# A change to a kernel

A Trainium2 kernel in Tile. Each change is traced through the code before it is run; then its result is given, and at the end why.

## The inputs

From the reference program:

~~~python
D_MODEL = 1024
BATCH = 1
SEQ = 1024
DEPTH = 1
N_MEM = 256
Q_BLOCK = 128
RMS_EPS = 1e-6
NEG_INF = -1e30
ROPE_THETA = 10000.0
POS_OFFSET_MAX = 1024
DIFF_HEADS = 8
DIFF_HALF_DIM = 32
DIFF_V_DIM = 2 * DIFF_HALF_DIM
DIFF_QK_WIDTH = DIFF_HEADS * 2 * DIFF_HALF_DIM
DIFF_WIDTH = DIFF_HEADS * DIFF_V_DIM
MLA_HEADS = 8
MLA_Q_RANK = 256
MLA_KV_RANK = 128
MLA_NOPE_DIM = 64
MLA_ROPE_DIM = 32
MLA_QK_DIM = MLA_NOPE_DIM + MLA_ROPE_DIM
MLA_V_DIM = 64
MLA_WIDTH = MLA_HEADS * MLA_V_DIM
MIX_WIDTH = DIFF_WIDTH + MLA_WIDTH
IN_SPLITS = (DIFF_QK_WIDTH,
             2 * DIFF_QK_WIDTH,
             2 * DIFF_QK_WIDTH + DIFF_WIDTH,
             2 * DIFF_QK_WIDTH + DIFF_WIDTH + MLA_Q_RANK,
             2 * DIFF_QK_WIDTH + DIFF_WIDTH + MLA_Q_RANK + MLA_KV_RANK)
IN_PROJ_WIDTH = IN_SPLITS[-1] + MLA_ROPE_DIM
MEM_HEADS = 4
MEM_HEAD_DIM = 128
MEM_WIDTH = MEM_HEADS * MEM_HEAD_DIM
N_GROUPS = 4
EXPERTS_PER_GROUP = 8
N_EXPERTS = N_GROUPS * EXPERTS_PER_GROUP
def setup_inputs(seed=0):
    out = dict(first_inputs(seed))
    for name, value in second_inputs(seed + 1).items():
        if name != "x":
            out[name + "_2"] = value
    return out
def setup_inputs(seed=0):
    import zlib
    import numpy as np
    out = dict(_drawn_inputs(seed))
    spreads = {}
    factors = {'diff_lambda_k2': 7.369,
     'norm_cross_g': 5.804,
     'norm_mem_g': 4.333,
     'b_group_router': 11.488,
     'b_expert_router': 3.342,
     'fox_q_gain_2': 7.179,
     'fox_k_gain_2': 8.0,
     'mlstm_i_bias_2': 200.0,
     'mlstm_h_gain_2': 4.057,
     'swa_q_gain_2': 8.0,
     'swa_k_gain_2': 8.0,
     'swa_sinks_2': 200.0,
     'rel_bias_2': 3.206}
    for name, (base, spread) in spreads.items():
        noise = np.random.default_rng([zlib.crc32(name.encode()), seed]).standard_normal(out[name].shape)
        drawn = base * np.exp(spread * noise) if base else spread * noise
        out[name] = jnp.asarray(drawn.astype(out[name].dtype))
    for name, factor in factors.items():
        out[name] = (out[name] * factor).astype(out[name].dtype)
    return out
~~~

## The kernel

This version passes the check below. Parts that the changes do not touch are left out, as marked.

~~~python
import math
from fractions import Fraction
from contextlib import ExitStack
import numpy as np
import concourse.bass as bass
import concourse.tile as tile
from concourse import mybir
from concourse._compat import with_exitstack
F32 = mybir.dt.float32
F32R = mybir.dt.float32r
I32 = mybir.dt.int32
U32 = mybir.dt.uint32
AF = mybir.ActivationFunctionType
OP = mybir.AluOpType
# ... lines 15 to 17 left out
P = 128
S = 1024
# ... lines 20 to 33 left out
def _gain_cols():
    col = 0
    for name, width in (
        ("norm_mix_g", 8), ("norm_cross_g", 8), ("norm_mem_g", 8), ("norm_ffn_g", 8),
# ... lines 38 to 46 left out
class K:
    def __init__(self, ctx, tc, a, out):
# ... lines 49 to 52 left out
        self.cp = ep(tc.tile_pool(name="cp", bufs=1))
        self.wp = ep(tc.tile_pool(name="wp", bufs=2))
        self.dp = ep(tc.tile_pool(name="dram", bufs=1, space=DRAM))
        self.pp = ep(tc.tile_pool(name="pp", bufs=2, space=PSUM))
# ... lines 57 to 60 left out
    def t(self, pool, shape, dt=F32, tag=None, bufs=None):
        return pool.tile(shape, dt, name=self.nm(tag), tag=tag, bufs=bufs)
    def ps(self, tag="mm", shape=(P, 512), bufs=None):
        return self.pp.tile(list(shape), F32, name=self.nm(tag), tag=tag, bufs=2)
    def hi(self, out, x):
        self.nc.scalar.copy(out, x)
    def lo(self, out, x, h, eng=None):
        (eng or self.nc.vector).tensor_tensor(out, x, h.bitcast(F32), op=OP.subtract)
    def load_w(self, src, kc, f):
        nc = self.nc
        out = []
        for c0 in range(0, kc, 4):
            n = min(4, kc - c0)
            raw = self.t(self.wp, [P, 4, P], tag="wraw", bufs=3)[:, :n, :f]
            nc.sync.dma_start(raw, src[c0 * P:(c0 + n) * P, :].rearrange("(c p) f -> p c f", p=P))
            h = self.t(self.wp, [P, 4, P], F32R, tag="whi", bufs=4)[:, :n, :f]
            self.hi(h, raw)
            l = self.t(self.wp, [P, 4, P], F32R, tag="wlo", bufs=4)[:, :n, :f]
            self.lo(l, raw, h, nc.gpsimd)
            out += [(h[:, i], l[:, i]) for i in range(n)]
        return out
    def mm3(self, out, pairs):
        n = len(pairs)
        for i, ((lh, ll), (rh, rl)) in enumerate(pairs):
            self.nc.tensor.matmul(out, lh, rh, start=(i == 0), stop=False)
            self.nc.tensor.matmul(out, lh, rl, start=False, stop=False)
            self.nc.tensor.matmul(out, ll, rh, start=False, stop=(i == n - 1))
    def consts(self):
# ... lines 89 to 95 left out
        for name, src, m in (("identr", "ident", 1.0), ("nmaskr", "cmask", -1.0), ("nonesr", "ones", -1.0)):
            c[name] = self.t(cp, [P, P], F32R, tag=name)
            nc.vector.tensor_scalar(c[name], c[src], m, None, op0=OP.mult)
# ... lines 99 to 101 left out
    def rstd(self, pool, ss, scale, extra=1.0, eps=EPS, den=None):
# ... lines 103 to 105 left out
        if den is None:
            V.tensor_scalar(v, ss, scale, eps, op0=OP.mult, op1=OP.add)
        else:
            V.scalar_tensor_tensor(t, den, eps, den, op0=OP.mult, op1=OP.mult)
# ... lines 110 to 119 left out
        ps = self.ps(tag)[:, :nb * k]
# ... lines 121 to 125 left out
        ps = self.ps(tag)[:, :n * P]
# ... lines 127 to 129 left out
    def norm_part(self, pool, xs, gain, t0, w, hh, hl, half=512, sqb=3, tag="T"):
        nc = self.nc
        nch = len(xs)
        sl = slice(t0, t0 + w)
        acc = None
        for c in range(nch):
            sq = self.t(pool, [P, half], tag="sq", bufs=sqb)[:, :w]
            nc.scalar.activation(sq, xs[c][:, sl], AF.Square)
            if acc is not None:
                nc.vector.tensor_tensor(sq, sq, acc, op=OP.add)
            acc = sq
        r = self.rows(self.rstd(pool, self.sums(acc, self.c["ones"][:, 0:1], tag), 1.0 / (nch * P)), tag)
        for c in range(nch):
            if hl is None:
                nc.vector.scalar_tensor_tensor(hh[c][:, sl], xs[c][:, sl], self.g(gain, c), r, op0=OP.mult, op1=OP.mult)
                continue
            y = self.t(pool, [P, half], tag="ny", bufs=2)[:, :w]
            nc.vector.scalar_tensor_tensor(y, xs[c][:, sl], self.g(gain, c), r, op0=OP.mult, op1=OP.mult)
            self.hi(hh[c][:, sl], y)
            self.lo(hl[c][:, sl], y, hh[c][:, sl], nc.gpsimd if c % 2 else nc.vector)
    def proj_t(self, w, hh, hl, m, ntok, sink):
        kc = len(hh)
        for t0 in range(0, ntok, 512):
            n = min(512, ntok - t0)
            ps = self.ps()[:m, :n]
            self.mm3(ps, [(w[c], (hh[c][:, t0:t0 + n], hl[c][:, t0:t0 + n])) for c in range(kc)])
            sink(ps, t0, n)
    def split_scaled(self, th, tl, x, c):
        c = float(np.float32(c))
        self.nc.scalar.activation(th, x, AF.Copy, scale=c)
        self.nc.vector.scalar_tensor_tensor(tl, x, c, th.bitcast(F32), op0=OP.mult, op1=OP.subtract)
    def split_sink(self, th, tl):
        def f(ps, t0, n):
            self.hi(th[:, t0:t0 + n], ps)
            self.lo(tl[:, t0:t0 + n], ps, th[:, t0:t0 + n])
        return f
    def first(self):
# ... lines 167 to 169 left out
        self.mix = [self.dp.tile([P, S], F32, name=f"mix{j}") for j in range(4)]
# ... lines 171 to 173 left out
        with ExitStack() as aes:
# ... lines 175 to 177 left out
            with tc.tile_pool(name="xp1", bufs=2) as xp:
                for t0 in range(0, S, 512):
                    xs = []
                    for c in range(8):
                        x = self.t(xp, [P, 512], tag=f"x{c}", bufs=2)
                        nc.sync.dma_start(x, a["xT"][c * P:(c + 1) * P, t0:t0 + 512])
                        xs.append(x)
                    self.norm_part(xp, xs, "norm_mix_g", 0, 512, *([y[:, t0:t0 + 512] for y in z] for z in (hh, hl)))
            sp = des.enter_context(tc.tile_pool(name="dsp", bufs=1, side="right"))
            ap = aes.enter_context(tc.tile_pool(name="dap", bufs=2))
# ... lines 188 to 204 left out
            with tc.tile_pool(name="mlad", bufs=1, side="right") as mp:
                self.mark("mlapre")
                self.mla_proj(mp)
# ... lines 208 to 210 left out
            self.xs = [self.x[:, c] for c in range(8)]
# ... lines 212 to 222 left out
            tp = mes.enter_context(tc.tile_pool(name="outt", bufs=1, side="right"))
            self.mark("wout2")
            mn = [self.mla_norm(tp, mo, 0)]
        with tc.tile_pool(name="outn", bufs=1) as np_:
# ... lines 227 to 236 left out
        pqi = self.t(pool, [P, NB], I32, tag="pqi", bufs=1)
        nc.sync.dma_start(pqi, a["positions"].rearrange("o (b p) -> p (o b)", p=P))
        npq = self.t(pool, [P, NB], tag="npq", bufs=1)
        nc.vector.tensor_copy(npq, pqi)
        nc.vector.tensor_scalar(npq, npq, -1.0, None, op0=OP.mult)
        return posk, npq
    def mla_norm(self, tp, mo, t0, pool=None):
        mh, ml = ([self.t(pool or tp, [P, 512], F32R, tag=f"{n}{c}", bufs=1) for c in range(4)] for n in ("mlh", "mll"))
        self.norm_part(tp, [m[:, t0:t0 + 512] for m in mo], "mla_out_g", 0, 512, mh, ml, sqb=2)
        return mh, ml
# ... lines 247 to 266 stand in the diff
            w = self.load_w(a["w_out"][512:1024, c * P:(c + 1) * P], 4, P)
            ps = self.ps()
            self.mm3(ps, [(w[i], (mn[0][i], mn[1][i])) for i in range(4)])
            nc.vector.tensor_tensor(self.xs[c][:, t0:t0 + 512], ps, self.xs[c][:, t0:t0 + 512], op=OP.add)
    def lam_const(self):
        nc, cp = self.nc, self.cp
        col, _ = GAINS["lam"]
        g = self.c["gains"]
        pr = self.t(cp, [32, 2], tag="lampr")
        nc.vector.tensor_tensor(pr[:, 0:1], g[0:32, col:col + 1], g[0:32, col + 1:col + 2], op=OP.mult)
        nc.vector.tensor_tensor(pr[:, 1:2], g[0:32, col + 2:col + 3], g[0:32, col + 3:col + 4], op=OP.mult)
        ps = self.ps()[:, :2]
        nc.tensor.matmul(ps, self.c["ones"][0:32, :], pr, start=True, stop=True)
# ... lines 280 to 282 left out
        nc.vector.scalar_tensor_tensor(lam, e[:, 1:2], 0.6 - 0.8, e[:, 0:1], op0=OP.add, op1=OP.subtract)
        return lam
    def latents(self, hh, hl, sp):
        nc, a = self.nc, self.a
        for f0, f in ((0, P), (P, P), (2 * P, P), (3 * P, 64)):
            w = self.load_w(a["w_lat"][:, f0:f0 + f], 8, f)
            def sink(ps, t0, n):
                y = self.t(sp, [P, 512], tag="lat", bufs=1)
                nc.scalar.copy(y[:f, :n], ps)
                nc.sync.dma_start(self.lat[f0:f0 + f, t0:t0 + n], y[:f, :n])
            self.proj_t(w, hh, hl, f, S, sink)
# ... lines 294 to 307 stand in the diff
                        self.split_scaled(th[r], tl[r], ps[r], -(32 ** -0.5) * 2.0 ** (2 * j + h + 1))
                else:
                    self.hi(th, ps)
                    self.lo(tl, ps, th)
                for r, src in enumerate((th, tl, th, tl) if nmq == "q" else (th, th, tl, tl)):
                    nc.sync.dma_start(d[:, 32 * r:32 * r + 32, t0:t0 + n], src.bitcast(F32))
            self.proj_t(w, hh, hl, P, S, sink)
            out.append(d)
            if nmq == "q":
                vd = next(v)
        return out + [vd]
    def diff_pair(self, sp, j, d, pos, lam):
        nc, V = self.nc, self.nc.vector
        posk, npq = pos
        qd, kd, vd = d
        opair = self.t(sp, [P, S], tag="opair", bufs=1)
        den = self.row_sums(sp)
        for h in range(2):
            slope = 2.0 ** -(2 * j + h + 1)
            stk = []
            for m in range(2):
                for n, x in (("q", qd), ("k", kd)):
                    s = self.t(sp, [P, S], F32R, tag=f"s{n}{m}", bufs=2)
                    nc.sync.dma_start(s.bitcast(F32), x[2 * h + m])
                    stk.append(s)
            vs = self.head_values(sp, vd, h)
            for g in range(4):
                pth, ptl = self.pt_chunks(sp, 2 * g + 2)
                for i in range(2):
                    qb = 2 * g + i
                    nk = (qb + 1) * P
                    dist = self.t(sp, [P, S], tag="dist", bufs=2)
                    nc.scalar.activation(dist[:, :nk], posk[:, :nk], AF.Abs, bias=npq[:, qb:qb + 1])
                    nc.gpsimd.tensor_tensor(dist[:, qb * P:nk], dist[:, qb * P:nk], self.c["cmask"], op=OP.add)
                    st = self.t(sp, [P, 4], tag="st", bufs=6)
                    pr = []
                    for m in range(2):
                        sps = self.ps("S", (P, S), 2)
                        for k0 in range(0, nk, 512):
                            kn = min(512, nk - k0)
                            nc.tensor.matmul(sps[:, k0:k0 + kn], stk[2 * m][:, qb * P:(qb + 1) * P], stk[2 * m + 1][:, k0:k0 + kn], start=True, stop=True)
                        p = self.t(sp, [P, S], tag="p", bufs=4)
                        V.tensor_tensor_reduce(p[:, :nk], sps[:, :nk], dist[:, :nk], slope, 3e38, OP.add, OP.min, st[:, m:m + 1])
                        nc.scalar.activation(p[:, :nk], p[:, :nk], AF.Exp, scale=-1.0, bias=st[:, m:m + 1], accum_out=(den[:, qb, h:h + 1], st[:, 2:3])[m])
                        pr.append(p)
# ... lines 353 to 359 stand in the diff
            self.pv(*late)
        self.head_norm(opair, "diff_out_g", sp, 1.0 - 0.2, den.rearrange("p b h -> p (b h)"), tags=("p", 4))
        nc.sync.dma_start(self.mix[j], opair)
    def rope_tables(self, pool, tp):
        nc, a, V = self.nc, self.a, self.nc.vector
        pi = self.t(tp, [P, NB], I32, tag="ra")
        nc.sync.dma_start(pi, a["positions"].rearrange("o (b p) -> p (o b)", p=P))
        pf = self.t(tp, [P, NB], tag="rf")
        V.tensor_copy(pf, pi)
        fr = self.t(tp, [P, 32], tag="rfr")
# ... lines 370 to 380 left out
        for i, c in enumerate(TWO_PI):
# ... lines 382 to 394 left out
        for name, x in (("cos", n), ("sin", ang)):
# ... lines 396 to 398 left out
            for q in range(2):
# ... lines 400 to 402 left out
                nc.scalar.copy(y[:, q * 512:(q + 1) * 512], ps)
            out.append(y)
        return out
    def mla_proj(self, tp):
# ... lines 407 to 415 left out
        for t0 in range(0, S, 512):
            self.norm_part(tp, lat[2:], "mla_kv_norm_g", t0, 512, [ckh], [ckl], sqb=2, tag="mm")
            self.norm_part(tp, lat[:2], "mla_q_norm_g", t0, 512, cqh, cql, sqb=2, tag="mm")
        def to_dram(dst, rows, th, tl):
            for i, x in enumerate((th, tl)):
                nc.sync.dma_start(dst[i], x[rows].bitcast(F32))
        def pair(w, sh, sl, dst, j, scale):
            th, tl = (self.t(tp, [P, S], F32R, tag=n) for n in ("mth", "mtl"))
            def sink(ps, t0, n):
                self.split_scaled(th[:, t0:t0 + n], tl[:, t0:t0 + n], ps, scale)
            self.proj_t(w, sh, sl, P, S, sink if scale != 1.0 else self.split_sink(th, tl))
            to_dram(dst[:, 2 * j:2 * j + 2, 0:64], slice(0, P), th, tl)
        def keys(j):
            pair(self.load_w(a["w_ukv"][:, j * P:(j + 1) * P], 1, P), [ckh], [ckl], self.mk, j, 1.0)
        def queries(j):
            pair(self.load_w(a["w_uq"][:, j * P:(j + 1) * P], 2, P), cqh, cql, self.mq, j, sc)
        wv = self.load_wide(a["w_ukv"][:, 512:1024])
        for tt in range(NB):
# ... lines 434 to 440 stand in the diff
            nc.sync.dma_start(self.mv[:, tt], vs.rearrange("p h a d -> p h (a d)").bitcast(F32))
        cos, sin = self.rope_tables(tp, tp)
        kp, ks = (self.t(tp, [32, S], tag=f"lat{i}") for i in range(2))
        nc.sync.dma_start(kp, self.lat[384:416, :])
        nc.sync.dma_start(ks, self.lat[416:448, :])
        V.tensor_tensor(kp, kp, cos[0:32], op=OP.mult)
        V.tensor_tensor(ks, ks, sin[0:32], op=OP.mult)
        V.tensor_tensor(kp, kp, ks, op=OP.add)
        th, tl = (self.t(tp, [P, S], F32R, tag=n) for n in ("mth", "mtl"))
        self.hi(th[0:32], kp)
        self.lo(tl[0:32], kp, th[0:32])
        for n in range(8):
            to_dram(self.mk[:, n, 64:96], slice(0, 32), th, tl)
        for g in range(2):
            w0 = self.load_w(a["w_uq"][:, 512 + g * P:512 + (g + 1) * P], 2, P)
            w1 = self.load_w(a["w_uq"][:, 768 + g * P:768 + (g + 1) * P], 2, P)
            y = self.t(tp, [P, S], tag="qpy")
            self.proj_t(w0, cqh, cql, P, S, lambda ps, t0, n: V.tensor_tensor(y[:, t0:t0 + n], ps, cos[:, t0:t0 + n], op=OP.mult))
            def sink(ps, t0, n):
                z = self.t(tp, [P, 512], tag="qpz")
                V.tensor_tensor(z, ps, sin[:, t0:t0 + n], op=OP.mult)
                V.tensor_tensor(y[:, t0:t0 + n], y[:, t0:t0 + n], z, op=OP.add)
            self.proj_t(w1, cqh, cql, P, S, sink)
            th, tl = (self.t(tp, [P, S], F32R, tag=n) for n in ("mth", "mtl"))
            self.split_scaled(th, tl, y, sc)
            to_dram(self.mq[:, 4 * g:4 * g + 4, 64:96], slice(0, P), th, tl)
# ... lines 467 to 469 left out
    def mla_pair(self, sp, j, dst):
        nc, c, V = self.nc, self.c, self.nc.vector
        den = self.row_sums(sp)
        for h in range(2):
# ... lines 474 to 478 left out
                    nc.sync.dma_start(s.bitcast(F32), x[i, n])
                    stk.append(s)
            qh, ql, kh, kl = stk
            vs = self.head_values(sp, self.mv, n)
            def scores(sps, qb, k0, kn):
                q = slice(qb * P, qb * P + P)
                last = k0 + kn == (qb + 1) * P
                o = sps[:, k0:k0 + kn]
                nc.tensor.matmul(o, qh[:, q], kh[:, k0:k0 + kn], start=True, stop=False)
                nc.tensor.matmul(o, qh[:, q], kl[:, k0:k0 + kn], start=False, stop=False)
# ... lines 489 to 495 stand in the diff
        self.ck = self.dp.tile([2, 4, P, 256], F32, name="ckd")
        self.cv = self.dp.tile([2, 2, P, 512], F32, name="cvd")
        with tc.tile_pool(name="memp", bufs=1, side="right") as mp:
            mh, ml = ([self.t(mp, [P, 256], F32R, tag=f"{n}{c}") for c in range(8)] for n in ("mh", "ml"))
            ms = []
            for c in range(8):
# ... lines 502 to 514 stand in the diff
            pv = [self.ps(), self.ps()]
            for c in range(8):
                wh, wl = self.load_wide(a["w_mem_kv"][c * P:(c + 1) * P, 512:1024])
                for i in range(2):
                    sl = slice(i * P, i * P + P)
                    for n, (l, r) in enumerate(((mh[c], wh), (mh[c], wl), (ml[c], wh))):
                        nc.tensor.matmul(pv[i], l[:, sl], r, start=(c == 0 and n == 0), stop=(c == 7 and n == 2))
            for i in range(2):
                store(self.cv[:, i], pv[i], 512)
    def cross(self):
        self.mark("crossq")
        nc, tc, a, c = self.nc, self.tc, self.a, self.c
        with ExitStack() as es:
            cp = es.enter_context(tc.tile_pool(name="crp", bufs=1))
            kh, kl = ([self.t(cp, [P, 256], F32R, tag=f"{n}{h}") for h in range(4)] for n in ("ckh", "ckl"))
            vh, vl = ([self.t(cp, [P, 512], F32R, tag=f"{n}{h}") for h in range(2)] for n in ("cvh", "cvl"))
            for src, parts in ((self.ck, (kh, kl)), (self.cv, (vh, vl))):
                for i in range(2):
                    for h, x in enumerate(parts[i]):
                        nc.sync.dma_start(x.bitcast(F32), src[i, h])
            q = {}
            with tc.tile_pool(name="chp", bufs=1, side="right") as hp:
                for t0 in range(0, S, 512):
                    hh, hl = ([self.t(hp, [P, 512], F32R, tag=f"{n}{i}", bufs=1) for i in range(8)] for n in ("hh", "hl"))
                    self.norm_part(hp, [x[:, t0:t0 + 512] for x in self.xs], "norm_cross_g", 0, 512, hh, hl)
                    qh, ql = q[t0] = [[self.t(cp, [P, 512], F32R, tag=f"{n}{t0}{h}") for h in range(4)] for n in ("cqh", "cql")]
                    for h in range(4):
                        w = self.load_w(a["w_mem_q"][:, h * P:(h + 1) * P], 8, P)
                        self.proj_t(w, hh, hl, P, 512, lambda ps, _, n: self.split_scaled(qh[h], ql[h], ps, P ** -0.5))
            sp = es.enter_context(tc.tile_pool(name="csp", bufs=2))
            for t0 in range(0, S, 512):
# ... lines 546 to 548 left out
                for g in range(2):
                    pth, ptl = self.pt_chunks(sp, 8, 4)
                    for i in range(2):
                        qs = slice((2 * g + i) * P, (2 * g + i + 1) * P)
                        sps = self.ps("S", (P, S), 2)
                        for h in range(4):
                            self.mm3(sps[:, h * 256:(h + 1) * 256], [((qh[h][:, qs], ql[h][:, qs]), (kh[h], kl[h]))])
# ... lines 556 to 558 left out
                        nc.vector.tensor_reduce(st[:, 0:4], sps.rearrange("p (h k) -> p h k", h=4), axis=AX.X, op=OP.max, negate=True)
                        for h in range(4):
                            sl = slice(h * 256, (h + 1) * 256)
                            nc.scalar.activation(p[:, sl], sps[:, sl], AF.Exp, bias=st[:, h:h + 1], accum_out=st[:, 4 + h:5 + h])
                        nc.vector.reciprocal(st[:, 8:12], st[:, 4:8])
                        nc.gpsimd.tensor_tensor(p4, p4, st[:, 8:12, None].to_broadcast([P, 4, 256]), op=OP.mult)
                        self.transp(p, S, pth, ptl, i * P)
                    for h in range(4):
                        o = self.ps("T")[:, :256]
                        for kb in range(2):
                            v = slice(h * P, h * P + P)
                            i = 2 * h + kb
                            for n, (l, r) in enumerate(((vh[kb], pth), (vl[kb], pth), (vh[kb], ptl))):
                                nc.tensor.matmul(o, l[:, v], r[i // 4][:, i % 4], start=(kb == 0 and n == 0), stop=(kb == 1 and n == 2))
                        qs = slice(g * 256, (g + 1) * 256)
                        self.hi(oh[h][:, qs], o)
                        self.lo(ol[h][:, qs], o, oh[h][:, qs])
                self.mark("wmemo")
                for i in range(8):
                    w = self.load_w(a["w_mem_o"][:, i * P:(i + 1) * P], 4, P)
                    ps = self.ps()
                    self.mm3(ps, [(w[h], (oh[h], ol[h])) for h in range(4)])
                    nc.vector.tensor_tensor(self.xs[i][:, t0:t0 + 512], ps, self.xs[i][:, t0:t0 + 512], op=OP.add)
# ... lines 582 to 604 left out
    def route(self, pool, rp, lg):
# ... lines 606 to 619 left out
        den = self.t(rp, [P, NB, 1], tag="den")
        V.tensor_tensor(den, pk[0], pk[1], op=OP.add)
        V.reciprocal(den, den)
        wt = self.t(rp, [P, NB, 2], tag="wt")
        wm = self.t(pool, [P, NB, 2], tag="wm")
        for k in range(2):
            V.tensor_tensor(wt[:, :, k:k + 1], pk[k], den, op=OP.mult)
            V.tensor_tensor(wt[:, :, k:k + 1], wt[:, :, k:k + 1], gg, op=OP.mult)
        of = [self.t(rp, [P, NB, 4, 8], tag=f"of{k}") for k in range(2)]
# ... lines 629 to 638 left out
        off = self.t(rp, [P, NB + 1, 32], tag="off")
        V.memset(off[:, 0], 0.0)
        t3 = tot.rearrange("p (t e) -> p t e", e=32)
        for t in range(NB):
            V.tensor_tensor(off[:, t + 1], off[:, t], t3[:, t], op=OP.add)
        pos = self.t(rp, [P, NB, 32], tag="pos")
        V.tensor_tensor(pos, pin.rearrange("p (t e) -> p t e", e=32), off[:, 0:NB], op=OP.add)
        nov = self.t(rp, [P, 32, 7], tag="nov7")
        m7 = c["m128"]
        V.tensor_tensor(nov, off[:, NB, :, None].to_broadcast([P, 32, 7]), m7[:, None, :].to_broadcast([P, 32, 7]), op=OP.is_gt)
# ... lines 649 to 706 left out
    def expert(self, ep, idx, wgu, wd, hrow):
# ... lines 708 to 722 left out
        tp = self.ps("T")
# ... lines 724 to 726 left out
        nc.scalar.copy(ht.rearrange("p c t -> p (c t)"), tp[:, :256])
        y = self.t(ep, [P, D], tag="y", bufs=2)
        yp = self.ps("S", (P, S), 2)
# ... lines 730 to 732 left out
        nc.scalar.copy(y, yp)
        return y
    def moe(self):
# ... lines 736 to 740 left out
        with ExitStack() as es:
            wpool = es.enter_context(tc.tile_pool(name="moew", bufs=3))
            with tc.tile_pool(name="moeh", bufs=1) as hp:
                hf = [self.t(hp, [P, S], tag=f"hf{i}") for i in range(8)]
                for t0 in range(0, S, 512):
                    self.norm_part(hp, self.xs, "norm_ffn_g", t0, 512, hf, None)
# ... lines 747 to 762 left out
                for tt in range(NB):
                    row = self.t(hp, [P, D], tag="row", bufs=2)
                    for q in range(2):
# ... lines 766 to 768 left out
                        nc.scalar.copy(row[:, q * 512:(q + 1) * 512], tp)
# ... lines 770 to 785 left out
            with tc.For_i(0, n, 1) as ob:
# ... lines 787 to 800 left out
                for i in range(8):
                    for t0 in range(0, S, 512):
                        ps = self.ps()
                        nc.tensor.matmul(ps, y[:, i * P:(i + 1) * P], it[:, t0:t0 + 512], start=True, stop=True)
                        nc.vector.tensor_tensor(self.xs[i][:, t0:t0 + 512], ps, self.xs[i][:, t0:t0 + 512], op=OP.add)
    def combine_norm(self, tp, hh, hl):
# ... lines 807 to 815 left out
        for t0 in range(0, S, 512):
# ... lines 817 to 849 left out
            V.scalar_tensor_tensor(t, sb[:, :, 0], EPS, sb[:, :, 1], op0=OP.mult, op1=OP.add)
            r = self.rows(self.rstd(tp, t, 1.0 / D, eps=EPS * EPS), "T")
            sl = slice(t0, t0 + 512)
            for n in range(8):
                y = self.t(tp, [P, 512], tag="ny", bufs=3)
                V.scalar_tensor_tensor(y, self.xs[n][:, sl], g12[:, n:n + 1], r, op0=OP.mult, op1=OP.mult)
                self.hi(hh[n][:, sl], y)
                self.lo(hl[n][:, sl], y, hh[n][:, sl], nc.gpsimd if n % 2 else V)
        for t0, s1 in zip((0, 512), first):
            r = self.rows(self.rstd(tp, s1, 1.0 / D), "T")
            for n in range(8):
# ... lines 861 to 867 stand in the diff
                qb = 2 * g + i
                nk = (qb + 1) * P
# ... lines 870 to 876 stand in the diff
        self.pv(*late)
    def pt_chunks(self, sp, nkb, bufs=3):
        n = (nkb + 3) // 4
        return tuple([self.t(sp, [P, 4, 256], F32R, tag=tag, bufs=bufs) for _ in range(n)] for tag in ("pth", "ptl"))
    def load_wide(self, src):
        nc = self.nc
        f = src.shape[1]
        raw = self.t(self.wp, [P, 512], tag="wraw", bufs=3)[:, :f]
        nc.sync.dma_start(raw, src)
        h = self.t(self.wp, [P, 512], F32R, tag="whi", bufs=4)[:, :f]
        self.hi(h, raw)
# ... lines 888 to 894 stand in the diff
            kn = min(4, nkb - k0)
            tp = self.ps("T")
            for i in range(kn):
# ... lines 898 to 905 stand in the diff
        for pt in (pth, ptl):
            for kb in range(nkb):
                q0 = P if kb == nkb - 1 else 0
                nc.tensor.matmul(o[:, q0:256], vs[:, kb], pt[kb // 4][:, kb % 4, q0:256], start=(pt is pth and kb == 0), stop=(pt is ptl and kb == nkb - 1))
        tmp = self.t(pool, [64, 256], tag="otmp", bufs=1)
        nc.scalar.copy(tmp, o[64:128, :256])
        nc.vector.tensor_tensor(dst, o[0:64, :256], tmp, op=OP.add)
    def head_rows(self, y, r, tag):
        self.nc.vector.tensor_copy(y.rearrange("p (b d) -> p b d", d=64), r[:, :, None].to_broadcast([P, 2 * NB, 64]))
        yield
        for t0 in range(0, S, 512):
# ... lines 917 to 919 left out
            yield slice(t0, t0 + 512), ps
    def head_scale(self, pool, opair, den, tags):
        r = self.t(pool, [P, 2 * NB], tag="hsr", bufs=2)
        self.nc.vector.reciprocal(r, den)
        rows = self.head_rows(self.t(pool, [P, S], tag=tags[0], bufs=tags[1]), r, "T")
        next(rows)
        for sl, ps in rows:
            self.nc.vector.tensor_tensor(opair[:, sl], opair[:, sl], ps, op=OP.mult)
    def head_norm(self, opair, gain, pool, extra, den, gi=0, tags=("hsq", 1)):
        for _ in self.norm_steps(opair, gain, pool, extra, den, gi, "T", tags):
            pass
    def norm_steps(self, y, gain, pool, extra, den=None, gi=0, tag="mm", tags=("hsq", 1)):
# ... lines 932 to 934 left out
        r = self.rstd(pool, self.sums(sq, self.c["halves"], tag), 1.0 / 64, extra, den=den)
        rows = self.head_rows(sq, r, tag)
        yield next(rows)
        for sl, ps in rows:
            nc.vector.scalar_tensor_tensor(y[:, sl], y[:, sl], self.g(gain, gi), ps, op0=OP.mult, op1=OP.mult)
# ... lines 940 to 942 left out
    def w2(self, name, j, f=P):
        o = self.OFF[name] + j * P
        return self.load_w(self.a["w_in_2"][:, o:o + f], 8, f)
    def second_mix(self):
# ... lines 947 to 951 left out
        with ExitStack() as es:
# ... lines 953 to 956 left out
            with tc.tile_pool(name="h2t", bufs=2) as tp:
# ... lines 958 to 976 left out
            def three(n, j, gains):
                v = self.value_steps(self.w2(n + "v", j), hh, hl, sp, ("qkh", 2, 512))
                q, k = (self.qk_steps(n + x, j, hh, hl, sp, gains and gains[i], c) for i, (x, c) in enumerate((("q", 0.125), ("k", 1.0))))
                next(v)
                next(q)
                vd = next(v)
                next(k)
                if gains:
                    next(q)
                gates(1)
                qd = next(q)
                gates(1)
                return qd, paced(k), vd
# ... lines 990 to 1009 left out
            vd = self.value_steps(self.w2("sv", 0), hh, hl, sp, ("qkh", 2, 512))
            next(vd)
            kd = self.qk_steps("sk", 0, hh, hl, sp, "swa_k_gain_2", 1.0)
            next(kd)
            vd = next(vd)
# ... lines 1015 to 1018 left out
            sink = self.swa_sinks(ap)
            for j in range(4):
# ... lines 1021 to 1024 left out
                if j % 2 == 0:
                    ks = self.head_keys(ap, kd, j // 2)
                    vs = self.head_values(ap, vd, j // 2)
                self.swa(ap, j, qd[j], ks, vs, bd, sink)
# ... lines 1029 to 1036 left out
    def value_steps(self, w, hh, hl, sp, tag):
        nc = self.nc
        d = self.dp.tile([P, NB, 2, P], F32, name=self.nm("vd"))
        vt = []
        def sink(ps, t0, n):
            vt.append(self.t(sp, [P, tag[2]], tag=tag[0], bufs=tag[1])[:, :n])
            nc.scalar.copy(vt[-1], ps)
        self.proj_t(w, hh, hl, P, S, sink)
        yield
        for t0, v in zip(range(0, S, 512), vt):
            vs = self.t(sp, [P, 4, 2, 2, 64], F32R, tag="vs", bufs=1)
            tp = self.ps()
            for i in range(4):
                nc.tensor.transpose(tp[:, i * P:(i + 1) * P], v[:, i * P:(i + 1) * P], self.c["ident"])
            tv = tp.rearrange("p (i h d) -> p i h d", i=4, h=2)
            for h in range(2):
                dst = vs[:, :, h]
                self.hi(dst[:, :, 0], tv[:, :, h])
                self.lo(dst[:, :, 1], tv[:, :, h], dst[:, :, 0])
            nc.sync.dma_start(d[:, t0 // P:t0 // P + 4].rearrange("p t h e -> p (t h e)"), vs.rearrange("p t h a e -> p (t h a e)").bitcast(F32))
        yield d
    def head_values(self, pool, vd, h):
        vs = self.t(pool, [P, NB, P], F32R, tag="hvs", bufs=2)
        self.nc.sync.dma_start(vs.bitcast(F32), vd[:, :, h])
        return vs
    def qk_steps(self, name, j, hh, hl, sp, gain, scale):
        nc = self.nc
        f = self.t(sp, [P, S], tag="qkf", bufs=2)
        self.proj_t(self.w2(name, j), hh, hl, P, S, lambda ps, t0, n: nc.scalar.copy(f[:, t0:t0 + n], ps))
# ... lines 1066 to 1070 left out
        for t0 in range(0, S, 512):
            th, tl = (self.t(sp, [P, 512], F32R, tag=t, bufs=2) for t in ("qkh", "qkl"))
            x = f[:, t0:t0 + 512]
            if scale == 1.0:
                self.hi(th, x)
                self.lo(tl, x, th)
            else:
                self.split_scaled(th, tl, x, scale)
            nc.sync.dma_start(d[0, :, t0:t0 + 512], th.bitcast(F32))
            nc.sync.dma_start(d[1, :, t0:t0 + 512], tl.bitcast(F32))
        yield d
    def head_stack(self, pool, d, h, parts, tag):
        s = self.t(pool, [P, S], F32R, tag=tag, bufs=2)
        for i, p in enumerate(parts):
# ... lines 1085 to 1088 left out
    def stack_scores(self, o, q, ks, k0, kn, last=True):
        self.nc.tensor.matmul(o, q, ks[0][:, k0:k0 + kn], start=True, stop=False)
        self.nc.tensor.matmul(o, q[0:64], ks[1][0:64, k0:k0 + kn], start=False, stop=last)
    def row_bcast(self, dst, cols):
        nc = self.nc
        for q in range(2):
# ... lines 1095 to 1099 left out
            nc.scalar.copy(dst[:, q * 512:(q + 1) * 512], ps)
    def small_cols(self, hh, hl, qp, sp):
        nc, a, c = self.nc, self.a, self.c
        V = nc.vector
        w = self.load_w(a["w_small"], 8, 12)
# ... lines 1105 to 1107 left out
        self.proj_t(w, hh, hl, 12, S, lambda ps, t0, n: nc.scalar.activation(zt[:, t0:t0 + n], ps, AF.Identity, bias=bs))
# ... lines 1109 to 1127 left out
    def running_sums(self, qp, ls):
# ... lines 1129 to 1135 left out
        off = self.t(qp, [P, NB + 1, 12], tag="csoff", bufs=1)
        V.memset(off[:, 0], 0.0)
        t3 = tot.rearrange("p (t e) -> p t e", e=12)
        for t in range(NB):
            V.tensor_tensor(off[:, t + 1], off[:, t], t3[:, t], op=OP.add)
        cs = self.t(qp, [P, NB, 12], tag="cs", bufs=1)
        V.tensor_tensor(cs, pin.rearrange("p (t e) -> p t e", e=12), off[:, 0:NB], op=OP.add)
        return cs
    def fox_decay(self, ap, sp, cs):
# ... lines 1145 to 1151 left out
        self.hi(ck, cb)
        self.lo(cl, cb, ck)
# ... lines 1154 to 1156 left out
    def fox(self, sp, j, d, ck):
        nc, c = self.nc, self.c
        qd, kd, vd = d
        opair = self.t(sp, [P, S], tag="opair", bufs=1)
        den = self.row_sums(sp)
        for h in range(2):
            n = 2 * j + h
            r = slice(32 * n, 32 * n + 32)
            qs, ks = self.head_stack(sp, qd, h, (0, 1), "hq"), self.head_keys(sp, kd, h)
            vs = self.head_values(sp, vd, h)
            def scores(sps, qb, k0, kn):
                last = k0 + kn == (qb + 1) * P
                o = sps[:, k0:k0 + kn]
                self.stack_scores(o, qs[:, qb * P:(qb + 1) * P], ks, k0, kn, last=False)
                nc.tensor.matmul(o, c["nonesr"][r], ck[r, k0:k0 + kn], start=False, stop=not last)
                if last:
                    nc.tensor.matmul(sps[:, qb * P:k0 + kn], c["identr"], c["nmaskr"], start=False, stop=True)
            self.attend(sp, scores, lambda sps, qb, nk: self.softmax_rows(sp, sps, nk, den[:, qb, h:h + 1], 3), vs, opair[64 * h:64 * h + 64])
        self.head_scale(sp, opair, den.rearrange("p b h -> p (b h)"), ("p", 3))
        nc.sync.dma_start(self.yd[j * P:(j + 1) * P, :], opair)
    def softmax_rows(self, sp, sps, nk, den, bufs):
        nc = self.nc
        st = self.t(sp, [P, 4], tag="st", bufs=6)
        p = self.t(sp, [P, S], tag="p", bufs=bufs)
        nc.vector.tensor_reduce(st[:, 0:1], sps[:, :nk], axis=AX.X, op=OP.max, negate=True)
        nc.scalar.activation(p[:, :nk], sps[:, :nk], AF.Exp, bias=st[:, 0:1], accum_out=den)
        return p
# ... lines 1184 to 1187 left out
    def out_gate(self, j, hh, hl, sp):
        nc, V = self.nc, self.nc.vector
        def sink(ps, t0, n):
            t = self.t(sp, [P, 512], tag="gate", bufs=2)
            nc.scalar.activation(t[:, :n], ps, AF.Exp, scale=-1.0)
            V.tensor_scalar(t[:, :n], t[:, :n], 1.0, None, op0=OP.add)
            V.reciprocal(t[:, :n], t[:, :n])
            nc.sync.dma_start(self.md[j * P:(j + 1) * P, t0:t0 + n], t[:, :n])
        self.proj_t(self.w2("mo", j), hh, hl, P, S, sink)
    def mlstm(self, sp, j, d, cols, cs):
        nc, c = self.nc, self.c
        V = nc.vector
        qd, kd, vd = d
        gg, gmx, floor = cols
        opair = self.t(sp, [P, S], tag="opair", bufs=1)
        den = self.row_sums(sp)
        for h in range(2):
            n = 2 * j + h
            qs, ks = self.head_stack(sp, qd, h, (0, 1), "hq"), self.head_keys(sp, kd, h)
            vs = self.head_values(sp, vd, h)
# ... lines 1208 to 1214 left out
            def scores(sps, qb, k0, kn):
                self.stack_scores(sps[:, k0:k0 + kn], qs[:, qb * P:(qb + 1) * P], ks, k0, kn)
            def probs(sps, qb, nk):
                gd = self.t(sp, [P, P], tag="gd", bufs=2)
                ng = gmx[:, qb, n:n + 1]
                fl = floor[:, qb, n:n + 1]
                V.tensor_tensor_reduce(gd, gb[:, nk - P:nk], c["nmask"], 1.0, bm[:, qb:qb + 1], OP.add, OP.max, ng)
                V.tensor_tensor(fl, ng, cs[:, qb, 8 + n:9 + n], op=OP.add)
                nc.scalar.activation(fl, fl, AF.Exp, scale=-1.0)
                V.tensor_scalar(ng, ng, -1.0, None, op0=OP.mult)
                st = self.t(sp, [P, 4], tag="st", bufs=6)
                p = self.t(sp, [P, S], tag="p", bufs=3)
                if qb:
                    nc.scalar.activation(p[:, :nk - P], gb[:, :nk - P], AF.Exp, bias=ng)
                nc.scalar.activation(p[:, nk - P:nk], gd, AF.Exp, bias=ng)
                V.tensor_tensor_reduce(p[:, :nk], sps[:, :nk], p[:, :nk], 1.0, 0.0, OP.mult, OP.add, st[:, 0:1])
                V.scalar_tensor_tensor(st[:, 1:2], st[:, 0:1], -1.0, st[:, 0:1], op0=OP.mult, op1=OP.max)
                V.tensor_tensor(den[:, qb, h:h + 1], st[:, 1:2], fl, op=OP.max)
                return p
# ... lines 1234 to 1262 left out
    def swa(self, sp, j, qd, ks, vs, bd, sinks):
# ... lines 1264 to 1267 left out
        den = self.row_sums(sp)
        for h in range(2):
# ... lines 1270 to 1273 left out
            for g in range(2):
                pth, ptl = (self.t(sp, [P, 4, 256], F32R, tag=t, bufs=3).rearrange("p k (x q) -> p (k x) q", q=P) for t in ("pth", "ptl"))
                i0 = 7 * g
                sps = self.ps("S", (P, S), 2)
# ... lines 1278 to 1280 left out
                for i in range(4):
                    qb = 4 * g + i
                    k0 = max(0, qb - 1) * P
                    nk = (qb + 1) * P - k0
# ... lines 1285 to 1291 left out
                for i in range(0, 4, 2):
# ... lines 1293 to 1300 left out
                    src = tp[:, :m * P].rearrange("p (k q) -> p k q", q=P)
# ... lines 1302 to 1306 left out
    def band_pv(self, vs, pth, ptl, q0, i0, dst, pool):
# ... lines 1308 to 1310 left out
        for i, b in enumerate(order):
            lo, hi = max(b, q0), min(b + 2, q0 + 4)
            cols, src = slice((lo - q0) * P, (hi - q0) * P), slice(lo + b - i0, hi + b - i0)
# ... lines 1314 to 1318 left out
    def conv(self, hh, hl, sp):
        nc = self.nc
        V = nc.vector
        for j in range(2):
# ... lines 1323 to 1326 left out
            def sink(ps, t0, n):
                V.tensor_tensor(z[:, 2 + t0:2 + t0 + n], ps, z[:, 2 + t0:2 + t0 + n], op=OP.mult)
# ... lines 1329 to 1336 left out
    def gate_halves(self, units, hh, hl, sp, halves=(0, 512)):
# ... lines 1338 to 1348 left out
    def merge(self):
# ... lines 1350 to 1352 left out
        self.xs = [self.x[:, i] for i in range(8)]
        tes, mes, yes = ExitStack(), ExitStack(), ExitStack()
        tp = tes.enter_context(tc.tile_pool(name="fft", bufs=1, side="right"))
        mp = mes.enter_context(tc.tile_pool(name="mgp", bufs=1, side="right"))
# ... lines 1357 to 1362 left out
        def gated(t0):
            hs = slice(t0, t0 + 512)
            yh, yl = ([self.t(yp, [P, 512], F32R, tag=f"{n}{i}") for i in range(10)] for n in ("yh", "yl"))
            mh, ml = ([self.t(mp, [P, 512], F32R, tag=f"{n}{i}") for i in range(8)] for n in ("mh", "ml"))
# ... lines 1367 to 1396 left out
        sp = yes.enter_context(tc.tile_pool(name="mys", bufs=1))
# ... lines 1398 to 1407 left out
        sp = ep(tc.tile_pool(name="ffs", bufs=2))
# ... lines 1409 to 1423 left out
    def ff_in(self, sp, f0, n, act, fh, halves):
        nc, a = self.nc, self.a
        for i in range(n):
# ... lines 1427 to 1435 left out
            for t0 in halves:
                sl = slice(t0, t0 + 512)
# ... lines 1438 to 1443 left out
    def ff_out(self, f0, n, act, out=None):
        nc = self.nc
        for i in range(8):
            w = self.load_w(self.a["w_down_2"][f0 * P:(f0 + n) * P, i * P:(i + 1) * P], n, P)
            def sink(ps, t0, m):
                sl = slice(t0, t0 + m)
                nc.vector.tensor_tensor(self.xs[i][:, sl], ps, self.xs[i][:, sl], op=OP.add)
                if out is not None:
                    nc.sync.dma_start(out[i * P:(i + 1) * P, sl], self.xs[i][:, sl])
# ... lines 1453 to 1538 left out
~~~

## The check

Each version is built for the chip and then run in the instruction-level simulator with its race detector on. The run must end, and the outputs must be finite and agree with the reference within bounds. A version can fail by a data race, a semaphore race, a deadlock, NaN or inf, wrong values, a read of memory that it has not written, or a refusal by the build. The simulator fills memory that was never written with NaN and refuses most reads of bytes that still belong to an earlier tile. Tile gives a tile its slot at its first write; tiles of one tag take their slots in the order in which the code first writes them, while other ready work may be reordered; a deadlock over slots is found when the kernel is built.

## Change 1, to the kernel above

~~~diff
--- before.py
+++ after.py
@@ -247,20 +247,21 @@
     def out_first(self):
         nc, tc, a = self.nc, self.tc, self.a
         with tc.tile_pool(name="mxp", bufs=1, side="right") as mp:
-            mh, ml = ([self.t(mp, [P, S], F32R, tag=f"{n}{c}") for c in range(4)] for n in ("mh", "ml"))
-            for c in range(4):
-                for t0 in range(0, S, 512):
-                    sl = slice(t0, t0 + 512)
-                    y = self.t(mp, [P, 512], tag="my", bufs=1)
-                    nc.sync.dma_start(y, self.mix[c][:, sl])
-                    self.hi(mh[c][:, sl], y)
-                    self.lo(ml[c][:, sl], y, mh[c][:, sl], nc.gpsimd)
             for c in range(8):
                 nc.sync.dma_start(self.xs[c], a["xT"][c * P:(c + 1) * P, :])
-                w = self.load_w(a["w_out"][0:512, c * P:(c + 1) * P], 4, P)
-                def sink(ps, t0, n):
-                    nc.vector.tensor_tensor(self.xs[c][:, t0:t0 + n], ps, self.xs[c][:, t0:t0 + n], op=OP.add)
-                self.proj_t(w, mh, ml, P, S, sink)
+            for t0 in range(0, S, 512):
+                sl = slice(t0, t0 + 512)
+                mh, ml = ([self.t(mp, [P, 512], F32R, tag=f"{n}{c}") for c in range(4)] for n in ("mh", "ml"))
+                for c in range(4):
+                    y = self.t(mp, [P, 512], tag="my", bufs=2)
+                    nc.sync.dma_start(y, self.mix[c][:, sl])
+                    self.hi(mh[c], y)
+                    self.lo(ml[c], y, mh[c], nc.gpsimd)
+                for c in range(8):
+                    w = self.load_w(a["w_out"][0:512, c * P:(c + 1) * P], 4, P)
+                    ps = self.ps()
+                    self.mm3(ps, [(w[i], (mh[i], ml[i])) for i in range(4)])
+                    nc.vector.tensor_tensor(self.xs[c][:, sl], ps, self.xs[c][:, sl], op=OP.add)
     def out_second(self, mn, t0):
         nc, a = self.nc, self.a
         for c in range(8):
@@ -294,14 +295,14 @@
     def diff_proj(self, j, hh, hl, sp):
         nc, a = self.nc, self.a
         w = self.load_w(a["w_in"][:, 1024 + j * P:1024 + (j + 1) * P], 8, P)
-        v = self.value_steps(w, hh, hl, sp, ("qkh", 3, 512))
+        v = self.value_steps(w, hh, hl, sp, ("qkh", 2, 512))
         next(v)
         out = []
         for nmq, off in (("q", 0), ("k", 512)):
             w = self.load_w(a["w_in"][:, off + j * P:off + (j + 1) * P], 8, P)
             d = self.dp.tile([4, P, S], F32, name=self.nm("ds"))
             def sink(ps, t0, n):
-                th, tl = (self.t(sp, [P, 512], F32R, tag=t, bufs=3) for t in ("qkh", "qkl"))
+                th, tl = (self.t(sp, [P, 512], F32R, tag=t, bufs=2) for t in ("qkh", "qkl"))
                 if nmq == "q":
                     for h in range(2):
                         r = slice(64 * h, 64 * h + 64)
@@ -353,7 +354,7 @@
                     V.reciprocal(st[:, 3:4], st[:, 2:3])
                     V.scalar_tensor_tensor(st[:, 3:4], st[:, 3:4], den[:, qb, h:h + 1], lam, op0=OP.mult, op1=OP.mult)
                     V.scalar_tensor_tensor(pr[0][:, :nk], pr[1][:, :nk], st[:, 3:4], pr[0][:, :nk], op0=OP.mult, op1=OP.add)
-                    self.transp(pr[0], nk, pth, ptl, i * P)
+                    self.transp(pr[0], nk, pth, ptl, i * P, sp)
                     if i == 0 and g:
                         self.pv(*late)
                 late = vs, pth, ptl, 2 * g + 2, opair[64 * h:64 * h + 64, g * 256:(g + 1) * 256], sp
@@ -434,7 +435,7 @@
             ps = self.ps()
             sl = slice(tt * P, tt * P + P)
             self.mm3(ps, [((ckh[:, sl], ckl[:, sl]), wv)])
-            vs = self.t(tp, [P, 8, 2, 64], F32R, tag="mvs", bufs=2)
+            vs = self.t(tp, [P, 8, 2, 64], F32R, tag="mvs", bufs=1)
             src = ps.rearrange("p (h d) -> p h d", d=64)
             self.hi(vs[:, :, 0], src)
             self.lo(vs[:, :, 1], src, vs[:, :, 0])
@@ -489,7 +490,7 @@
                 nc.tensor.matmul(o, ql[:, q], kh[:, k0:k0 + kn], start=False, stop=not last)
                 if last:
                     nc.tensor.matmul(sps[:, qb * P:k0 + kn], c["identr"], c["nmaskr"], start=False, stop=True)
-            self.attend(sp, scores, lambda sps, qb, nk: self.softmax_rows(sp, sps, nk, den[:, qb, h:h + 1], 4), vs, dst[64 * h:64 * h + 64])
+            self.attend(sp, scores, lambda sps, qb, nk: self.softmax_rows(sp, sps, nk, den[:, qb, h:h + 1], 4), vs, dst[64 * h:64 * h + 64], sp)
         self.head_scale(sp, dst, den.rearrange("p b h -> p (b h)"), ("p", 4))
     def mem_kv(self):
         nc, tc, a = self.nc, self.tc, self.a
@@ -502,13 +503,15 @@
                 m = self.t(mp, [P, 256], tag=f"m{c}")
                 nc.sync.dma_start(m, a["memT"][c * P:(c + 1) * P, :])
                 ms.append(m)
-            self.norm_part(mp, ms, "norm_mem_g", 0, 256, mh, ml, half=256, tag="mm")
+            self.norm_part(mp, ms, "norm_mem_g", 0, 256, mh, ml, half=256, sqb=2, tag="mm")
             def store(dst, ps, n):
-                th, tl = (self.t(mp, [P, 512], F32R, tag=t)[:, :n] for t in ("cth", "ctl"))
-                self.hi(th, ps)
-                self.lo(tl, ps, th)
-                for i, x in enumerate((th, tl)):
-                    nc.sync.dma_start(dst[i], x.bitcast(F32))
+                for n0 in range(0, n, 256):
+                    sl = slice(n0, n0 + 256)
+                    th, tl = (self.t(mp, [P, 256], F32R, tag=t) for t in ("cth", "ctl"))
+                    self.hi(th, ps[:, sl])
+                    self.lo(tl, ps[:, sl], th)
+                    for i, x in enumerate((th, tl)):
+                        nc.sync.dma_start(dst[i, :, sl], x.bitcast(F32))
             for h in range(4):
                 w = self.load_w(a["w_mem_kv"][:, h * P:(h + 1) * P], 8, P)
                 self.proj_t(w, mh, ml, P, 256, lambda ps, t0, n: store(self.ck[:, h], ps, n))
@@ -861,7 +864,7 @@
                 y = self.t(tp, [P, 512], tag="xd", bufs=3)
                 V.scalar_tensor_tensor(y, self.xs[n][:, t0:t0 + 512], self.g("norm_final_g", n), r, op0=OP.mult, op1=OP.mult)
                 nc.sync.dma_start(self.xd[n * P:(n + 1) * P, t0:t0 + 512], y)
-    def attend(self, sp, scores, probs, vs, dst):
+    def attend(self, sp, scores, probs, vs, dst, raw=None):
         for g in range(4):
             pth, ptl = self.pt_chunks(sp, 2 * g + 2)
             for i in range(2):
@@ -870,7 +873,7 @@
                 sps = self.ps("S", (P, S), 2)
                 for k0 in range(0, nk, 512):
                     scores(sps, qb, k0, min(512, nk - k0))
-                self.transp(probs(sps, qb, nk), nk, pth, ptl, i * P)
+                self.transp(probs(sps, qb, nk), nk, pth, ptl, i * P, raw)
                 if i == 0 and g:
                     self.pv(*late)
             late = vs, pth, ptl, 2 * g + 2, dst[:, g * 256:(g + 1) * 256], sp
@@ -888,7 +891,7 @@
         l = self.t(self.wp, [P, 512], F32R, tag="wlo", bufs=4)[:, :f]
         self.lo(l, raw, h, nc.gpsimd)
         return h, l
-    def transp(self, p, nk, pth, ptl, off):
+    def transp(self, p, nk, pth, ptl, off, raw=None):
         nc = self.nc
         nkb = nk // P
         for k0 in range(0, nkb, 4):
@@ -898,8 +901,14 @@
                 nc.tensor.transpose(tp[:, i * P:(i + 1) * P], p[:, (k0 + i) * P:(k0 + i + 1) * P], self.c["ident"])
             src = tp[:, :kn * P].rearrange("p (k q) -> p k q", q=P)
             h, l = (x[k0 // 4][:, :kn, off:off + P] for x in (pth, ptl))
-            self.hi(h, src)
-            self.lo(l, src, h)
+            if not raw:
+                self.hi(h, src)
+                self.lo(l, src, h)
+                continue
+            y = self.t(raw, [P, 4, P], tag="praw", bufs=2)[:, :kn]
+            nc.scalar.copy(y, src)
+            nc.vector.tensor_copy(h, y)
+            self.lo(l, y, h, nc.gpsimd)
     def pv(self, vs, pth, ptl, nkb, dst, pool):
         nc = self.nc
         o = self.ps("T")
~~~

### Trace

1. The hunks in order.
 - `out_first`: `mh`/`ml` shrink from `[P, S]` to `[P, 512]`, are written once per `t0`, and `my` goes to two slots; the eight `xs[c]` loads move up front; `proj_t` becomes `mm3` into `self.ps()`.
 - `diff_proj`: tag `qkh` goes from 3 to 2 slots for the value tiles and for `th`; `qkl` goes from 3 to 2.
 - `diff_pair`: `transp` receives `sp`.
 - `mla_proj`: `mvs` goes from 2 slots to 1.
 - `mla_pair`: `attend` receives `sp`.
 - `mem_kv`: `sqb=2`, and `store` works in 256-column halves.
 - `attend`: passes `raw` on.
 - `transp`: with `raw`, PSUM is copied to `praw` (two 2 KiB slots), then `h` is made on VectorE and `l` on GpSimd.

2. `out_first`. For t0=0, `mh0..3` and `ml0..3` fill one slot each; the eight `mm3` calls read them. For t0=512 the new `mh0` tile waits for the release of the old one, whose last reader is the c=7 matmul of the first half. That matmul stands earlier in the code and needs only `w` and a `mm` slot, which the `tensor_tensor` add of c=5 frees. Does anything it waits for come later? No: `load_w` uses `wraw`, `whi`, `wlo`, none of which waits for the second half. The adds read `xs[c]` loaded above by `nc.sync.dma_start(self.xs[c], ...)`, a tracked write. The K range is still 4 chunks of 128, and the output is 512 fp32, one bank. This hunk closes.

3. `diff_proj`, tags first. `value_steps` receives `("qkh", 2, 512)`, and its sink does `vt.append(self.t(sp, [P, tag[2]], tag=tag[0], bufs=tag[1])[:, :n])`. `proj_t(w, hh, hl, P, S, sink)` runs t0=0 and t0=512, so two tiles v0 and v1 are written by `nc.scalar.copy(vt[-1], ps)`. Then comes `yield`. Their readers, `nc.tensor.transpose(tp[...], v[...], ident)`, stand after that yield. So after `next(v)` both `qkh` slots hold live tiles.

4. The next code is the "q" turn of the loop. `proj_t` runs the q matmuls for t0=0 into a `mm` tile, call it pq0, and calls the sink. The sink makes a third `qkh` tile th0, first written by `self.split_scaled(th[r], tl[r], ps[r], ...)`. With two slots, th0 waits for v0 to be released. For t0=512 there is pq1, and th1 comes after th0 in the order of `qkh`. Only after this `proj_t` does the code reach `if nmq == "q": vd = next(v)`, which issues the transposes.

5. Question: can the transposes simply run early, since other ready work may be reordered? Their operand v0 is ready, but their destination is `tp = self.ps()`, tag `mm`, and `ps` always asks for `bufs=2`. The tiles of that tag are first written in code order: pq0, pq1, tp. The earlier `mm` tiles of the v projection are released once the scalar copies into v0 and v1 are done, so pq0 and pq1 occupy the two slots. `tp` then needs pq0 or pq1 released.

6. Following the waits round: pq0 is released after its readers, the `split_scaled` instructions (ScalarE `activation` and VectorE `scalar_tensor_tensor`). The `activation` writes th0, which needs v0's or v1's slot. v0 is released only after its four transposes into `tp`. `tp` needs a slot of `mm`, thus pq0 or pq1. pq1 is no way out, since its sink writes th1, later in the order of `qkh` than th0. v1 is no way out, since its transposes go into the second `tp`, later still. The cycle pq0 → th0 → v0 → tp → pq0 has no free member.

7. Check against the old count, which must not deadlock. With 3 slots, th0 takes the third slot, pq0 is read and released, and th1 waits for v0. `tp` takes the slot of pq0, the transposes of v0 run, v0 is released, th1 is written and pq1 is freed for the second `tp`. So three was exactly enough, and two closes the ring.

8. Does the existing `three` in the second mix, also with `("qkh", 2, 512)`, contradict this? There the order is `next(v)`, `next(q)`, `vd = next(v)`. The printed opening of `qk_steps` copies its PSUM into `qkf`, a different tag, and `qkh` appears in its later loop, before `yield d`. The first step's unprinted lines lie before that loop. The PSUM of q is therefore freed without a `qkh` slot, and the transposes proceed. The two callers differ in just the deciding point.

9. Remaining places.
 - `mvs` with one slot: the next token block waits for the DMA to `self.mv[:, tt]`, which was issued earlier, so nothing circular.
 - `sqb=2` in `mem_kv`: sq of c=2 takes the slot of c=0, last read by the add of c=1; this closes.
 - `store`: for n=256 one trip, for n=512 two; `dst[i, :, sl]` is `[P, 256]` on both sides, and the second `cth` waits for the first one's DMA.

10. `transp` with `raw`: GpSimd reads `y` and `h` and writes `l`, all in SBUF. PSUM is read only by ScalarE, which respects the Trainium skill's PSUM statement that GpSimd cannot reach it. `y` is `[P, kn, 128]`, like `h` and `l`. `praw` is written by `nc.scalar.copy(y, src)` before both readers, and its readers depend on no later tile. Space: `praw` adds 4 KiB per partition to the pool it sits in; the `qkh`/`qkl` cut returns 4 KiB in the first mix. The total cannot be formed from the printed lines.

11. Weighing. The slot cycle in `diff_proj` holds on any schedule that keeps the first-write order within `qkh` and `mm`, and it is met at the first call, when the kernel is built. No other hunk shows a fault. The forecast is a deadlock over tile slots, found at build.

Verdict before the run: it deadlocks (chance of passing: 4 in 100).

### Result

The version deadlocked.

~~~text
DeadlockException: Deadlock detected!
Tile qkh_118_448 (needed by I-450, InstActivation from kernel.py::159) is waiting for a slot of tag 'qkh' of pool 'dsp' (bufs=2); all of that tag's slots are held by qkh_107_381, qkh_109_408.
Tile dist_167_657 (needed by I-658, InstActivation from kernel.py::341) is waiting for a slot of tag 'dist' of pool 'dap' (bufs=2); all of that tag's slots are held by dist_149_608, dist_157_631.
Tile mm_124_494 (needed by I-495, InstMatmult from kernel.py::1059) is waiting for a slot of tag 'mm' of pool 'pp' (bufs=2); all of that tag's slots are held by mm_117_423, mm_120_458.
Tile whi_355_1341 (needed by I-1342, InstTensorCopy from kernel.py::66) is waiting for a slot of tag 'whi' of pool 'wp' (bufs=4); all of that tag's slots are held by whi_128_517, whi_131_523, whi_344_1274, whi_347_1280.
Tile wraw_374_1450 (needed by I-1451, InstDMACopy from kernel.py::75) is waiting for a slot of tag 'wraw' of pool 'wp' (bufs=3); all of that tag's slots are held by wraw_354_1339, wraw_357_1345, wraw_371_1444.
If the tiles on a line above must be live at the same time, raise bufs= for their tag or give some of them another tag.
  line 1544, in kernel: with tile.TileContext(nc, schedule_with_timeline_sim=True) as tc:
~~~

## Trying a fix

Steps 4 to 6 found this ring: qkh_118_448 is th0, qkh_107_381 and qkh_109_408 are v0 and v1, mm_124_494 is tp, mm_117_423 and mm_120_458 are pq0 and pq1. Transposing before the q projection breaks it and keeps the two slots.

~~~diff
--- before.py
+++ after.py
@@ -298,4 +298,5 @@
         v = self.value_steps(w, hh, hl, sp, ("qkh", 2, 512))
         next(v)
+        vd = next(v)
         out = []
         for nmq, off in (("q", 0), ("k", 512)):
@@ -315,6 +316,4 @@
             self.proj_t(w, hh, hl, P, S, sink)
             out.append(d)
-            if nmq == "q":
-                vd = next(v)
         return out + [vd]
     def diff_pair(self, sp, j, d, pos, lam):
~~~

Both `tp` tiles now precede pq0 in the order of `mm`, and need only the slots that the scalar copies into v0 and v1 free. The transposes release v0 and v1, so th0 and th1 find slots. The second `vs` waits only for the first one's DMA. No buffer grows. The remaining risk is a fault in another hunk, such as a race; none shows in the printed lines. Chance of passing: 82 in 100.

The patched version passed the check.

The patched version passed, and was not run on a chip: the ring is gone with `qkh` and `qkl` at two slots, and every line of the change is kept. The patch cures the fault. It gives up the q projection's place between the value copies and their transposes, so that the q products can no longer take `mm` slots ahead of the transposes. No run tested the other hunks alone.

## Why change 1 failed

The rule that decides the case is the stated one: tiles of one tag are first written in code order, so ready transposes cannot take a `mm` slot ahead of the q products. Before the change, the third `qkh` slot let the first q sink finish and free its product. The `dist`, `whi` and `wraw` lines are likely knock-on waits; the message does not name their cause.

On a chip. The build stops while the instructions are being ordered, so no program exists and nothing reaches a chip.

The trace in hindsight. The forecast was right, and steps 3 to 6 decided it.

One detail in step 7 is false: with three slots, "th1 waits for v0". `th1` can equally take the slot of `th0`, which is released after its `nc.sync.dma_start` copies, with no need of v0. That three suffices still holds.

Step 10 also goes too far in saying that the readers of `praw` "depend on no later tile". At g=2 and at g=3 `pt_chunks` gives two tiles per tag, so the second `pth` chunk at g=3 is a fourth tile for three slots. Its first write, `nc.vector.tensor_copy(h, y)`, waits for `self.pv(*late)`, which stands later and writes the later `T` tile `o`. No ring follows, because `nc.scalar.copy(y, src)` frees the `T` slots without a `pth` slot.

Step 8 rests partly on left-out lines of `qk_steps`, as it says. Step 10 left the space total open; the patched version keeps `praw` and the two-slot tags and builds, so that doubt is settled. It passed with the other hunks in place, and no second fault showed.

To carry over. When `bufs` of a shared tag is cut, count the tiles a suspended generator still holds across its `yield`, then follow what their readers need: if that output's tag is filled by products first written earlier, whose sink wants the cut tag, and the held tiles leave the cut tag no free slot, the slots close a ring.
